# A change to a kernel

A Trainium2 kernel in raw Bass. Each change is traced through the code before it is run; then its result is given, and at the end why.

## The inputs

From the reference program:

~~~python
D_MODEL = 2048
BATCH = 1
SEQ = 256
DEPTH = 1
DEC_BATCH = 1
DEC_SEQ = 32
PAST_LEN = 128
CHUNK = 64
HEAD_DIM = 64
H_A = 12
KV_A = 4
H_IDX = 8
D_IDX = 64
TOPK_MAX = 256
H_B = 10
KV_B = 2
WINDOW = 128
B_PREV = WINDOW // CHUNK
H_C = 10
C_PREV = 8
C_REACH = C_PREV * CHUNK
C_MAX_REL = 256
D_MIX = (H_A + H_B + H_C) * HEAD_DIM
D_FF = 5504
N_BUCKETS = 32
T5_MAX_DIST = 1024
EPS = 1e-6
NEG = -1e30
ATTN_SCALE = HEAD_DIM ** -0.5
IDX_SCALE = (H_IDX * D_IDX) ** -0.5
SPLIT_WIDTHS = (H_A * HEAD_DIM, KV_A * HEAD_DIM, KV_A * HEAD_DIM, H_IDX * D_IDX, D_IDX, H_IDX,
                H_B * HEAD_DIM, KV_B * HEAD_DIM, KV_B * HEAD_DIM,
                H_C * HEAD_DIM, H_C * HEAD_DIM, H_C * HEAD_DIM)
D_IN = sum(SPLIT_WIDTHS)
kernel_name = 'hybrid_streaming_encoder_step'
_drawn_inputs = setup_inputs
def setup_inputs(seed: int = 0) -> dict:
    key = jax.random.key(seed)
    ks = jax.random.split(key, 20)
    nrm = lambda k, shape, s: jax.random.normal(k, shape, jnp.float32) * s
    n_b = min(WINDOW, PAST_LEN)
    n_c = min(C_REACH, PAST_LEN)
    return {
        'x_prompt': nrm(ks[0], (BATCH, SEQ, D_MODEL), 1.0),
        'x_sample': nrm(ks[1], (DEC_BATCH, DEC_SEQ, D_MODEL), 1.0),
        'cache_a_k': nrm(ks[2], (DEPTH, DEC_BATCH, PAST_LEN, KV_A, HEAD_DIM), 1.0),
        'cache_a_v': nrm(ks[3], (DEPTH, DEC_BATCH, PAST_LEN, KV_A, HEAD_DIM), 1.0),
        'cache_a_kidx': nrm(ks[4], (DEPTH, DEC_BATCH, PAST_LEN, D_IDX), 1.0),
        'cache_b_k': nrm(ks[5], (DEPTH, DEC_BATCH, n_b, KV_B, HEAD_DIM), 1.0),
        'cache_b_v': nrm(ks[6], (DEPTH, DEC_BATCH, n_b, KV_B, HEAD_DIM), 1.0),
        'cache_c_k': nrm(ks[7], (DEPTH, DEC_BATCH, n_c, H_C, HEAD_DIM), 1.0),
        'cache_c_v': nrm(ks[8], (DEPTH, DEC_BATCH, n_c, H_C, HEAD_DIM), 1.0),
        'w_in': nrm(ks[9], (DEPTH, D_MODEL, D_IN), D_MODEL ** -0.5),
        'w_out': nrm(ks[10], (DEPTH, D_MIX, D_MODEL), D_MIX ** -0.5),
        'qk_norm': 1.0 + nrm(ks[11], (DEPTH, 6, HEAD_DIM), 0.01),
        'sinks': nrm(ks[12], (DEPTH, H_B), 0.5),
        'c_rel_bias': nrm(ks[13], (DEPTH, 2 * C_MAX_REL + 1, H_C), 0.1),
        't5_rel_bias': nrm(ks[14], (N_BUCKETS, H_A + H_B), 0.1),
        'norm_gains': 1.0 + nrm(ks[15], (DEPTH, 3, D_MODEL), 0.01),
        'w_ffn_gate': nrm(ks[16], (DEPTH, 2, D_MODEL, D_FF), D_MODEL ** -0.5),
        'w_ffn_up': nrm(ks[17], (DEPTH, 2, D_MODEL, D_FF), D_MODEL ** -0.5),
        'w_ffn_down': nrm(ks[18], (DEPTH, 2, D_FF, D_MODEL), D_FF ** -0.5),
    }
def setup_inputs(seed=0):
    import zlib
    import numpy as np
    out = dict(_drawn_inputs(seed))
    spreads = {}
    factors = {'qk_norm': 5.254, 'sinks': 8.0, 'c_rel_bias': 7.729, 't5_rel_bias': 4.903}
    for name, (base, spread) in spreads.items():
        noise = np.random.default_rng([zlib.crc32(name.encode()), seed]).standard_normal(out[name].shape)
        drawn = base * np.exp(spread * noise) if base else spread * noise
        out[name] = __import__('jax').numpy.asarray(drawn.astype(out[name].dtype))
    for name, factor in factors.items():
        out[name] = (out[name] * factor).astype(out[name].dtype)
    return out
~~~

## The kernel

This version passes the check below. Parts that the changes do not touch are left out, as marked.

~~~python
from contextlib import ExitStack
import numpy as np
import concourse.bass as bass
from concourse import mybir
ALU = mybir.AluOpType
ACT = mybir.ActivationFunctionType
AX_X = mybir.AxisListType.X
F32 = mybir.dt.float32
F32R = mybir.dt.float32r
P = 128
HD = 64
CHUNK = 64
H_A, KV_A, H_IDX, H_B, KV_B, H_C = 12, 4, 8, 10, 2, 10
# ... lines 14 to 30 left out
class Phase:
    def __init__(self, name, strips, tiles, n0, ld0, **more):
        self.name, self.strips, self.tiles, self.n0, self.ld0 = name, strips, tiles, n0, ld0
        self.more = more
def plan_phases(d_tiles, f_tiles):
    phases, n, ld = [], 0, 0
    thirds = [f_tiles - 2 * (f_tiles // 3), f_tiles // 3, f_tiles // 3]
    def add(name, strips, tiles, **more):
        nonlocal n, ld
        phases.append(Phase(name, strips, tiles, n, 0 if name == "wo" else ld, **more))
        n += strips
        ld += 0 if name == "wo" else strips
# ... lines 43 to 52 left out
            add("wo", d_tiles, 16)
# ... lines 54 to 57 left out
def encoder_step(nc, xp, xs, cak, cav, caki, cbk, cbv, cck, ccv, w_in, w_out, qk_norm, sinks, c_bias, t5_bias,
# ... lines 59 to 67 left out
    assert T_P == 2 * P and T_S == 32 and PAST == P and w_out.shape[1] == 16 * P
# ... lines 69 to 73 left out
    o_ka = o_qa + H_A * HD
# ... lines 75 to 79 left out
    o_kb = o_qb + H_B * HD
# ... lines 81 to 86 left out
    with ctx:
        def sb(name, shape, dt=F32, scope=ctx):
            return scope.enter_context(nc.sbuf_tensor(name, shape, dt))
        def sem(name):
            return ctx.enter_context(nc.semaphore(name))
# ... lines 92 to 94 left out
        raw = [sb(f"raw{s}", [P, 16, P]) for s in range(2)]
# ... lines 96 to 149 left out
        with ExitStack() as scope:
# ... lines 151 to 153 left out
            t5_rows = sb("t5_rows", [T5_BUCKETS, H_A + H_B], F32, scope)
# ... lines 155 to 157 left out
            vec_t5 = sb("vec_t5", [H_A + H_B, VEC], F32, scope)
# ... lines 159 to 170 left out
        q_scale = sb("q_scale", [P, 12])
        w_tok = sb("w_tok", [P, 3, H_IDX])
        top8 = sb("top8", [P, 8])
        CACHE_TILES = [(cache_rows[:, 0, :], kt_a[:, 0, T_P:T_P + PAST]), (cache_rows[:, 1, :], kt_a[:, 1, T_P:T_P + PAST]),
                       (cache_rows[:, 2, :], kt_i[:, T_P:T_P + PAST]), (cache_rows[:, 3, :], kt_b[:, T_P:T_P + PAST])]
        CACHE_TILES += [(cache_rows[:, 4 + i, :], kc_cache[:, i, :]) for i in range(5)]
        psum = [ctx.enter_context(nc.psum_tensor(f"bank{b}", [P, 512], F32)) for b in range(8)]
        bank_w = psum[0:2]
        bank_s = psum[2:4]
        bank_t = psum[4:6]
        bank_o = psum[6]
        bank_m = psum[7]
        vec_dram = nc.dram_tensor("bias_vectors", (H_A + H_B + H_C, VEC), F32, kind="Internal").ap()
        ld = [sem("strip_loaded0"), sem("strip_loaded1")]
        ld_wo = [sem("wo_strip_loaded0"), sem("wo_strip_loaded1")]
        hi_rdy = sem("w_hi_ready")
        lo_rdy = sem("w_lo_ready")
        used = sem("strip_multiplied")
        evac = sem("product_read")
        part_used = sem("wo_strip_half_multiplied")
        x_in = [sem(f"x_loaded{c}") for c in range(4)]
        xs_in = sem("x_sample_loaded")
        gains_in = sem("gains_loaded")
        small_in = sem("small_inputs_loaded")
        cache_in = sem("cache_rows_loaded")
        vcache_in = sem("v_cache_loaded")
        pool_built = sem("pool_constants_cleared")
        consts = sem("constants_built")
# ... lines 199 to 227 left out
        s_add = sem("scores_biased")
# ... lines 229 to 265 left out
        def strip_no(ph, j, s):
            return j * 2 + (ph.n0 + s)
        def buf(ph, s):
            return (ph.n0 + s) % 2
        def loaded(ph, j, s):
            return j * 32 + ((ph.ld0 + s) // 2 * 32 + (32 if buf(ph, s) else 16))
        def half_tiles(ph, half):
            return (slice(0, 8), slice(8, ph.tiles))[half ^ (ph.name == "wo")]
        def following(ph, j, s):
            if ph.name == "prep" and j * 2 + s == ph.strips - 1:
# ... lines 276 to 278 left out
            if isinstance(j, int) and j == ph.strips // 2 - 1 and ph.name != "prep":
                return (ph.next, 0, 0) if ph.next else None
            return ph, j + 1, 0
        def bodies(eng, ph, body, peel_first=False, strips=2):
            count = ph.strips // strips
# ... lines 284 to 286 left out
            with eng.Fori(start, count - 1) as i:
# ... lines 288 to 316 left out
        def misc_bank(m):
            return bank_o if isinstance(m, int) and m in PREP_MISC and m % 2 == 0 else bank_m
# ... lines 319 to 331 left out
        phase = {p.name: p for p in phases if p.name not in ("up", "down")}
# ... lines 333 to 342 left out
            return [group * 6 + u for u in ((0, 1), (2,), (3, 4, 5))[part]] if v >= 2 else []
        def run_sums(v):
            if v < 2 or v % 3 == 1 or v > 9:
                return None
            p = 1 if v % 3 == 0 else 0
            body = 4 + v // 3 if p else 5 + v // 3
            return MISC_A0 + 2 + (body - 5) * 2 + p, body, p
        def run_tile(body, p):
            return (PAIR_TILE["b"] if p else PAIR_TILE["c"]) + 4 if body == 4 else body - 5 + 3 * p
        def run_strip(x):
            return (phase["a"], x // 2, x % 2) if x < 6 else (phase["wo"], (x - 6) // 2, x % 2)
        def s_slot(U, u):
            return (U + u) % 4 if isinstance(U, int) and U >= RUN0 else u % 2
        def wo_bank(j, s):
            return (bank_m, bank_s[1])[s] if isinstance(j, int) and j == 1 else None
        def split_no(ph, j, s, half):
            if ph.name == "wo" and isinstance(j, int) and j == 1:
                return strip_no(ph, 1, 0) * 2 + (1 + s + 2 * half)
            return strip_no(ph, j, s) * 2 + (half + 1)
        def a_squares(b, p):
            return b * 2 + (5 + p + 1)
        def copied_by_act(k):
            return k % 2 == 1
        def scale_col(p, r):
            return 4 * p + 2 * r if r < 2 else 8 + 2 * p
        @block.sync
        def _(sp):
            sp.dma_start(xrow[0:T_S, 2, :], xs[0]).then_inc(xs_in, 16)
            def load_x(c):
                cols = slice(c * D // 4, (c + 1) * D // 4)
                sp.dma_start(xrow[:, 0:2, cols], xp[0, :, cols].rearrange("(t p) c -> p t c", p=P)).then_inc(x_in[c], 16)
            def pieces(ph, j, s):
                half = [slice(0, 8), slice(8, ph.tiles)]
                m = ph.more
                if ph.name == "up":
                    w = (w_gate if s == 0 else w_up)[0, m["ffn"]].rearrange("(k p) n -> p k n", p=P)
                    col = bass.ds(j * P + m["f0"] * P, P)
                    return [(raw[buf(ph, s)][:, k, :], w[:, k, col]) for k in half]
                if ph.name == "down":
                    f0, f1 = m["f0"], m["f0"] + m["size"]
                    w = w_down[0, m["ffn"], f0 * P:f1 * P].rearrange("(k p) n -> p k n", p=P)
                    col = bass.ds(j * 2 * P + s * P, P)
                    return [(raw[buf(ph, s)][:, k, :], w[:, k, col]) for k in half]
                w = w_in[0].rearrange("(k p) n -> p k n", p=P)
                if ph.name == "prep":
                    t = j * 2 + s
                    starts = [o_qi + i * P for i in range(4)] + [o_ki] + [o_ka + i * P for i in range(4)] + [o_kb, o_vb]
                    return [(raw[buf(ph, s)][:, k, :], w[:, k, starts[t]:starts[t] + P]) for k in half]
                raise AssertionError(ph.name)
            def w_in_cols(ph, s, cols):
                w = w_in[0].rearrange("(k p) n -> p k n", p=P)
                r = raw[buf(ph, s)]
# ... lines 395 to 397 left out
            def load(ph, j, s, what=None, landed=None):
                n = strip_no(ph, j, s)
                if not (isinstance(n, int) and n < 2):
                    sp.wait_ge(lo_rdy, n * 2 - 2)
                for dst, src in what or pieces(ph, j, s):
                    sp.dma_start(dst, src).then_inc(landed or ld[buf(ph, s)], 16)
            for ph in phases:
                if ph.name in ("up", "down"):
                    first = 1 if ph.n0 == 0 else 0
                    if first:
# ... lines 408 to 415 left out
                        for c in range(2):
                            sp.dma_start(qk_rows[:, c * HD:(c + 1) * HD], qk_norm[0]).then_inc(small_in, 16)
                        sp.dma_start(t5_rows[:, :], t5_bias).then_inc(small_in, 16)
                        sp.dma_start(hot[:, :], onehot).then_inc(small_in, 16)
                        sp.dma_start(c_rows[:, :, :], c_bias[0, 0:VEC].rearrange("(b p) h -> p b h", p=P)).then_inc(small_in, 16)
                        sp.dma_start(sink_rows[:, :, :].rearrange("p a b -> p (a b)"), bass.AP(sinks.tensor, 0, [[0, P], [1, H_B]])).then_inc(small_in, 16)
                        sp.dma_start(cache_rows[:, 0:2, :].rearrange("p t c -> p (t c)"), cak[0, 0].rearrange("t h d -> t (h d)")).then_inc(cache_in, 16)
                        for c in range(2):
                            sp.dma_start(cache_rows[:, 2, c * HD:(c + 1) * HD], caki[0, 0]).then_inc(cache_in, 16)
                        sp.dma_start(cache_rows[:, 3, :], cbk[0, 0].rearrange("t h d -> t (h d)")).then_inc(cache_in, 16)
                        sp.dma_start(cache_rows[:, 4:9, :].rearrange("p t c -> p (t c)"), cck[0, 0].rearrange("t h d -> t (h d)")).then_inc(cache_in, 16)
                        sp.dma_start(v_a[:, 2, :], cav[0, 0].rearrange("t h d -> t (h d)")).then_inc(vcache_in, 16)
                        sp.dma_start(v_b[:, 2, :], cbv[0, 0].rearrange("t h d -> t (h d)")).then_inc(vcache_in, 16)
                    with sp.Fori(first, ph.strips // 2) as j:
                        load(ph, j, 0)
                        load(ph, j, 1)
                elif ph.name == "prep":
                    for t in range(ph.strips):
                        load(ph, t // 2, t % 2)
                elif ph.name == "cb":
                    with sp.Fori(0, 5) as i:
                        load(ph, i * 2, 0, w_in_cols(ph, 0, [bass.ds(i * P + o_kc, P)]))
                        load(ph, i * 2, 1, w_in_cols(ph, 1, [bass.ds(i * P + o_qc, P)]))
                        load(ph, i * 2 + 1, 0, w_in_cols(ph, 0, [bass.ds(i * HD + o_qb, HD), bass.ds(i * HD + (o_qb + 5 * HD), HD)]))
                        load(ph, i * 2 + 1, 1, w_in_cols(ph, 1, [bass.ds(i * P + o_vc, P)]))
                elif ph.name == "a":
                    with sp.Fori(0, 3) as i:
                        for s in range(2):
                            c = o_qa + s * 6 * HD
                            load(ph, i, s, w_in_cols(ph, s, [bass.ds(i * HD + c, HD), bass.ds(i * HD + (c + 3 * HD), HD)]))
                else:
                    wo = w_out[0]
                    def wo_loads(j, ph=ph):
                        for s in range(2):
                            sp.wait_ge(lo_rdy, strip_no(ph, j, s) * 2 - 2)
                            col = bass.ds(j * 2 * P + s * P, P)
                            for g in range(2):
                                for c in range(2):
                                    r = (6 * g + 3 * c) * HD
                                    sp.dma_start(raw[buf(ph, s)][c * HD:(c + 1) * HD, 3 * g:3 * g + 3, :],
                                                 wo[r:r + 3 * HD, col].rearrange("(k p) n -> p k n", p=HD)).then_inc(ld_wo[s], 16)
                            for c in range(2):
                                r = (H_A + 5 * c) * HD
                                sp.dma_start(raw[buf(ph, s)][c * HD:(c + 1) * HD, 6:11, :],
                                             wo[r:r + 5 * HD, col].rearrange("(k p) n -> p k n", p=HD)).then_inc(ld_wo[s], 16)
                            r = (H_A + H_B) * HD
                            sp.dma_start(raw[buf(ph, s)][:, 11:16, :],
                                         wo[r:r + 5 * P, col].rearrange("(k p) n -> p k n", p=P)).then_inc(ld_wo[s], 16)
                    wo_loads(0)
                    wo_loads(1)
                    sp.wait_ge(lo_rdy, split_no(ph, 1, 0, 1))
                    with sp.Fori(2, ph.strips // 2) as j:
                        wo_loads(j)
        WO_LOADS = 7
        @block.tensor
        def _(pe):
            def products(ph, j, s, rhs, ks, n, first_k, last_k, when=None, bank=None):
                for k in ks:
                    if when:
                        when(k)
                    hi, lo = rhs(k)
                    b = buf(ph, s)
                    out = (bank or bank_w[b])[:, 0:NT]
                    pe.matmul(out, w_hi[b][:, k, :], hi, start=(k == first_k), stop=False)
                    pe.matmul(out, w_hi[b][:, k, :], lo, start=False, stop=False)
                    mm = pe.matmul(out, w_lo[b][:, k, :], hi, start=False, stop=(k == last_k))
                return mm
            def strip(ph, j, s, rhs, when=None, part=(0, None)):
                n = strip_no(ph, j, s)
# ... lines 485 to 487 left out
                if a < 8:
                    if a == 0:
                        pe.wait_ge(lo_rdy, n * 2 + 1)
                    mm = products(ph, j, s, rhs, range(a, min(b, 8)), n, 0, ph.tiles - 1, when)
                if b > 8:
                    if a <= 8:
                        pe.wait_ge(lo_rdy, n * 2 + 2)
# ... lines 495 to 508 left out
            def x_norm(index):
                pe.wait_ge(acc_rdy, DT * (index + 1))
                misc_begin([0, 1, MISC_END][index])
                if index == 0:
                    for rows, cols in ((P, slice(0, P)), (P, slice(P, T_P)), (T_S, slice(T_P, NT))):
                        mm = pe.matmul(bank_m[:, cols], mean_d[0:rows, :], sumsq[0:rows, cols], start=True, stop=True)
                    mm.then_inc(m_done, 1)
                    return
                pe.matmul(bank_m[:, 0:NT], mean_d[:, :], sumsq[:, :], start=True, stop=True).then_inc(m_done, 1)
# ... lines 518 to 536 left out
            def settled():
                pe.sem_inc(pe_passed, 1)
            def scores(U, r, b, q, kt, paired):
                if not (paired and b == 1) and not (isinstance(U, int) and U < 1):
                    pe.wait_ge(s_add, U)
                if r == 2:
                    settled()
                for c in range(2):
                    half = slice(c * HD, (c + 1) * HD)
                    mm = pe.matmul(bank_s[c][0:ROWS[r], b * T_P:b * T_P + NKEY[r]], q[half, TOK[r]],
                                   kt[half, KEY0[r]:KEY0[r] + NKEY[r]], start=True, stop=True)
                mm.then_inc(qk_done, 1)
            def turn_p(U, r, b, slot):
# ... lines 550 to 553 left out
                if r == 2:
                    settled()
# ... lines 556 to 619 left out
                piece(3)
                tp(4)
                tp(5)
                set_sums(*sums)
                for u in range(3, 6):
                    pv(u)
            def last_bodies():
                order = [11, 12, 13, 14, 15, 8, 9, 10, 6, 7, 0, 3, 1, 4, 2, 5]
                def wo(j, s, first, last):
                    ph, ks = phase["wo"], order[first:last]
                    n, bank = strip_no(ph, j, s), wo_bank(j, s)
                    if first == 0:
                        if bank is None:
                            pe.wait_ge(evac, n - 1)
                        elif s == 0:
                            pe.wait_ge(m_free, MISC_END)
                        else:
                            pe.wait_ge(s_add, 8 * 6)
                        pe.wait_ge(lo_rdy, split_no(ph, j, s, 0))
                    def when(k):
                        if k == order[8]:
                            pe.wait_ge(lo_rdy, split_no(ph, j, s, 1))
                    mm = products(ph, j, s, o_rhs, ks, n, order[0], order[-1], when, bank)
                    if last == 16:
                        mm.then_inc(used, 1)
                    return mm
                def piece(v):
                    j, k = divmod(v, 3)
                    if v < 9:
                        a, b = (0, 11, 22, 32)[k:k + 2]
                        for s in range(2):
                            lo, hi = max(a - 16 * s, 0), min(b - 16 * s, 16)
                            if lo < hi:
                                strip(phase["a"], j, s, h_rhs, part=(lo, hi))
                    elif v == 9:
                        pe.wait_ge(olo_rdy, 10)
                        wo(0, 0, 0, 8).then_inc(part_used, 1)
                    elif v == 10:
                        wo(0, 1, 0, 8).then_inc(part_used, 1)
                    elif v == 11:
                        pe.wait_ge(olo_rdy, 12)
                        wo(0, 0, 8, 12)
                        wo(0, 1, 8, 12)
                    elif v == 12:
                        pe.wait_ge(olo_rdy, 14)
                        wo(0, 0, 12, 14)
                        wo(0, 1, 12, 14)
                        wo(1, 0, 0, 5)
                    else:
                        wo(1, 0, 5, 8)
                def sc(g):
                    body, u = 4 + g // 6, g % 6
                    p, r = divmod(u, 3)
                    if r == 0:
                        pe.wait_ge(qn_rdy, body * 2 + (p + 1))
                    if g == 0:
                        pe.wait_ge(qk_rdy, body + (KEY_NORMS + 1))
                    if g == 2:
                        pe.wait_ge(kc_rdy, body + 1)
                    kt = (kt_c, kt_b)[p] if body == 4 else kt_a[:, p, :]
                    scores(RUN0 + g, r, g % 2, q_n[p], kt, True)
                def tp(g):
                    turn_p(RUN0 + g, g % 3, g % 2, s_slot(RUN0, g))
                def pv(g):
# ... lines 684 to 689 left out
                for v in range(14):
                    piece(v)
                    if v == 0:
                        pe.wait_ge(evac, phase["a"].n0)
                        turn_rows(MISC_A0, z_v, T_P)
                    for g in run_scored(v):
                        sc(g)
                    if v == 0:
                        turn_rows(MISC_A0 + 1, kt_c, T_P + PAST)
                    for g in run_outputs(v):
                        pv(g)
                    for g in run_scored(v - 1):
                        tp(g)
                    if run_sums(v):
                        m, body, p = run_sums(v)
                        set_sums(m, a_squares(body, p), False, (p,))
                wo(1, 1, 0, 3)
                pe.wait_ge(olo_rdy, 16)
                wo(0, 0, 14, 16)
                wo(0, 1, 14, 16)
                wo(1, 1, 3, 8)
                wo(1, 0, 8, 16)
                wo(1, 1, 8, 16)
                with pe.Fori(2, phase["wo"].strips // 2) as j:
                    wo(j, 0, 0, 16)
                    wo(j, 1, 0, 16)
            def prep_items(step):
                for it in PREP_ITEMS.get(step, []):
                    if it[0] == "n":
                        head_sum(misc_no[it], norm_no[it])
                    elif it[0] == "v":
                        tile, strips = {"va0": (2, 8), "va1": (3, 9), "vb": (9, 11)}[it[1]]
                        pe.wait_ge(evac, phase["prep"].n0 + strips)
                        turn_rows(misc_no[it], z_prep[:, tile, :], T_P)
                    elif it[0] == "k":
                        kt = {"ka0": kt_a[:, 0, :], "ka1": kt_a[:, 1, :], "ki": kt_i, "kb": kt_b}[it[1]]
                        if it[1] != "ki":
# ... lines 727 to 730 left out
                    elif it[0] == "w":
                        misc_begin(misc_no[it])
                        pe.wait_ge(evac, phase["prep"].n0 + 5)
# ... lines 734 to 736 left out
                    elif it[0] == "i":
                        u = it[1]
                        r, t = idx_units[u]
                        pe.wait_ge(evac, phase["prep"].n0 + 5)
                        if u >= 2:
                            pe.wait_ge(irelu, u - 1)
                        for c in range(2):
                            half = slice(c * HD, (c + 1) * HD)
                            mm = pe.matmul(psum[2 + u % 2 * 2 + c][0:ROWS[r], 0:NKEY[r]],
                                           z_prep[half, 4 + t, TOK[r]], kt_i[half, KEY0[r]:KEY0[r] + NKEY[r]],
# ... lines 747 to 767 left out
            def keep_warm(count):
                for _ in range(count):
                    pe.matmul(bank_m[:, :], warm[:, 0:P], warm, start=True, stop=True)
            def turn_others():
# ... lines 772 to 775 left out
                pe.matmul(b[0:H_A + H_B, 0:VEC], t5_rows[:, :], hot[:, :], start=True, stop=True).then_inc(start_tr, 1)
# ... lines 777 to 782 left out
                for half in range(2):
                    b = start_slot(TURNED + 3 + half)
                    for i in range(4):
                        mm = pe.transpose(b[:, i * P:(i + 1) * P], CACHE_TILES[4 * half + i][0], ident[:, :])
# ... lines 787 to 797 left out
            for i in range(8):
                pe.matmul(bank_m[:, 0:NT // 4], warm[:, 0:P], warm[:, 0:NT // 4], start=True, stop=True)
# ... lines 800 to 811 left out
            for ph in phases:
                if ph.name == "up":
# ... lines 814 to 830 left out
                    with pe.Fori(2 if ph.n0 == 0 else 1 if ph.more["first"] else 0, ph.strips // 2) as j:
                        strip(ph, j, 0, h_rhs)
                        strip(ph, j, 1, h_rhs)
                elif ph.name == "down":
# ... lines 835 to 850 left out
                    with pe.Fori(1 if final else 0, ph.strips // 2) as j:
# ... lines 852 to 855 left out
                elif ph.name == "prep":
# ... lines 857 to 859 left out
                    for t in range(2, ph.strips):
# ... lines 861 to 863 left out
                elif ph.name == "cb":
# ... lines 865 to 873 left out
                    with pe.Fori(2, 5) as i:
# ... lines 875 to 889 left out
                return paki[0, 0], saki[0, 0], 0, HD
            if name == "kb":
                return flat(pbk), flat(sbk)[P - T_S:P], 1, P
            cols = slice(int(name[2]) * P, (int(name[2]) + 1) * P)
            return flat(pak)[:, cols], flat(sak)[:, cols], 0, P
        @block.scalar
        def _(act):
            act.dma_start(gain_rows[:, :], gains[0].rearrange("g (k p) -> (g k) p", p=P)).then_inc(gains_in, 16)
            def split(at, halves=(0, 1)):
                if at is None:
                    return
                ph, j, s = at
                n = strip_no(ph, j, s)
                if 0 in halves:
                    if ph.name == "wo":
                        act.wait_ge(ld_wo[s], j * (16 * WO_LOADS) + 16 * WO_LOADS)
                    else:
                        act.wait_ge(ld[buf(ph, s)], loaded(ph, j, s))
                    if ph.name == "wo" and isinstance(j, int) and j == 1:
                        act.wait_ge(part_used, s + 1)
                    elif not (isinstance(n, int) and n < 2):
                        act.wait_ge(used, n - 1)
                elif ph.name == "wo" and isinstance(j, int) and j == 1:
                    act.wait_ge(used, n - 1)
                for half in halves:
                    k = half_tiles(ph, half)
                    b = buf(ph, s)
                    act.activation(w_hi[b][:, k, :], raw[b][:, k, :], ACT.Copy).then_inc(hi_rdy, 1)
            def h_tile(index, j):
# ... lines 919 to 922 left out
            def h_upper(index, j):
                act.activation(h_hi[:, j, :], xT[:, j, :], ACT.Copy, scale=g_cols[:, bass.ds(j + index * DT, 1)]).then_inc(hhi_rdy, 1)
            def x_norm(index):
# ... lines 926 to 929 left out
                act.activation(sd_x[:, :], bank_m[:, 0:NT], ACT.Sqrt, bias=eps[:, :]).then_inc(m_free, 1)
# ... lines 931 to 989 left out
            def prep_items(step):
                for it in PREP_ITEMS.get(step, []):
                    if it[0] == "n":
                        z, done = {"ka0": (0, 6), "ka1": (1, 7), "kb": (8, 10)}[it[1]]
                        squares(z_prep[:, z, :], phase["prep"].n0 + done)
# ... lines 995 to 1037 left out
            def last_bodies():
                for v in range(14):
# ... lines 1040 to 1047 left out
                    scored = run_scored(v)
                    if scored:
                        exps(RUN0, scored[0], v < 3 and scored[0] >= 3, 1.0 if v < 3 else -1.0)
                    if j >= 1 and k < 2:
                        out_hi((j + 3) * 6, k, run_tile(j + 3, k))
                    for g in run_scored(v - 1):
                        copy_t(RUN0, g)
                    if scored:
                        exps(RUN0, scored[1], v < 3 and scored[1] >= 3, 1.0 if v < 3 else -1.0)
                    if k == 1 and j < 3:
                        split(run_strip(2 * j + 2), (0,))
                        split(run_strip(2 * j + 2), (1,))
                        split(run_strip(2 * j + 3), (0,))
                    elif k == 1 and j == 3:
                        split((phase["wo"], 1, 0), (0,))
                        split((phase["wo"], 1, 1), (0,))
                    if run_sums(v):
                        m, body, p = run_sums(v)
                        set_deviation(m, body, False, (p,))
            def first_split(half):
                act.wait_ge((first_in, ld[0])[half], 16)
                act.activation(w_hi[0][:, 8 * half:8 * half + 8, :], raw[0][:, 8 * half:8 * half + 8, :], ACT.Copy).then_inc(hi_rdy, 1)
            act.wait_ge(warm_rdy, 1)
            act.activation(x_sd[:, :], warm[:, 0:3].bitcast(F32), ACT.Copy)
            act.wait_ge(start_cp, 1)
            for k in range(DT):
                act.wait_ge(start_tr, 2 + k)
                tile = bank_start[(1 + k) % len(bank_start)][:, 0:NT]
                act.activation(h_hi[:, k, :], tile, ACT.Copy, scale=g_cols[:, k:k + 1]).then_inc(hhi_rdy, 1)
                if copied_by_act(k):
                    act.activation(xT[:, k, :], tile, ACT.Copy).then_inc(x_cp_act, 1)
# ... lines 1079 to 1089 left out
            for ph in phases:
                if ph.name == "up":
                    F0 = sum(p.more["size"] for p in phases[:phases.index(ph)] if p.name == "up")
                    def body(j, ph=ph, F0=F0):
                        F = j + F0
                        n = strip_no(ph, j, 0)
# ... lines 1096 to 1117 left out
                elif ph.name == "down" or ph.name == "wo":
# ... lines 1119 to 1121 left out
                    def store_y(k, s):
# ... lines 1123 to 1128 left out
                        act.dma_start(yp[0].rearrange("(t p) c -> p t c", p=P)[:, :, bass.ds(k * P, P)], y_rows[:, s, 0:2, :])\
                           .then_inc(y_out[s], 16)
                        act.dma_start(ys[0][:, bass.ds(k * P, P)], y_rows[0:T_S, s, 2, :]).then_inc(y_out[s], 16)
                    def body(j, ph=ph, index=index, h_after=h_after, final=final):
                        for s in range(2):
                            if final:
                                split(following(ph, j, s))
                                if s == 1:
                                    store_y(j * 2, 0)
                                elif not (isinstance(j, int) and j == 0):
                                    store_y(j * 2 - 1, 1)
                                continue
                            if ph.name == "wo" and isinstance(j, int) and j < 2:
                                if j == 0 and s == 0:
                                    split((ph, 1, 0), (1,))
                                    split((ph, 1, 1), (1,))
                                if j == 1 and s == 1:
                                    split(following(ph, j, s))
                            else:
                                split(following(ph, j, s))
                            if h_after:
                                act.wait_ge(evac, strip_no(ph, j, s) + 1)
                                h_tile(index, j * 2 + s)
                    bodies(act, ph, body, peel_first=2 if ph.name == "wo" else final)
                    if final:
                        store_y(DT - 1, 1)
                elif ph.name == "prep":
                    def body(j, ph=ph):
                        split(following(ph, j, 0))
                        if isinstance(j, int) and j == 0:
# ... lines 1159 to 1161 left out
                    for t in range(2, ph.strips):
                        split(following(ph, t // 2, t % 2))
                        prep_items(t)
                elif ph.name == "cb":
# ... lines 1166 to 1174 left out
                    with act.Fori(2, 4) as i:
# ... lines 1176 to 1182 left out
        def _(dve):
# ... lines 1184 to 1188 left out
            def split(at, halves=(0, 1)):
                if at is None:
                    return
                ph, j, s = at
                n = strip_no(ph, j, s)
                for half in halves:
                    k = half_tiles(ph, half)
                    dve.wait_ge(hi_rdy, split_no(ph, j, s, half))
                    b = buf(ph, s)
                    dve.tensor_tensor(w_lo[b][:, k, :], raw[b][:, k, :], w_hi[b][:, k, :].bitcast(F32), ALU.subtract)\
                       .then_inc(lo_rdy, 1)
            def h_tile(index, j):
# ... lines 1201 to 1205 left out
                dve.scalar_tensor_tensor(h_lo[:, j, :], xT[:, j, :], g_cols[:, bass.ds(j + index * DT, 1)],
# ... lines 1207 to 1242 left out
            def smax(kind, body, u):
# ... lines 1244 to 1259 left out
                for c in range(2):
                    x = scale_col(p, r) + c
                    ins = dve.scalar_tensor_tensor(s_buf[slot][0:m, c, 0:n], bank_s[c][0:m, b * T_P:b * T_P + n], q_scale[0:m, x:x + 1],
                                                   bias_rev[p][0:m, c, rev], ALU.mult, ALU.add)
                ins.then_inc(s_add, 1)
                dve.wait_ge(s_add, U + (u + 1))
# ... lines 1266 to 1316 left out
            def last_bodies():
# ... lines 1318 to 1320 left out
                def part(x, half):
                    split(run_strip(x), (half,))
                def scales(m, p, body):
                    set_inverses(m, body, False, (p,))
                def whole(j, t):
                    dve.wait_ge(qn_rdy, j * 2 + (9 + t))
                    read(phase["a"].n0 + j * 2 + t, buf(phase["a"], t), z_q[t][:, :]).then_inc(evac, 1)
                for v in range(12):
                    j, k = divmod(v, 3)
                    g0, g1 = run_scored(v)
                    if k == 0 and j:
                        scales(MISC_A0 + 2 * j, 0, j + 4)
                    smax(*unit(g0))
                    if k == 1 and j:
                        scales(MISC_A0 + 1 + 2 * j, 1, j + 4)
                    smax(*unit(g1))
                    if k < 2 and j:
                        out_lo(j + 3, k, run_tile(j + 3, k))
                    if k and j < 3:
                        whole(j, k - 1)
                    inverse(*unit(g0))
                    if k == 0 and j:
                        part(2 * j + 1, 1)
                    if k == 2 and j < 3:
                        part(2 * j + 2, 1)
                    if k == 2 and j == 3:
                        split((phase["wo"], 1, 1), (0,))
                    inverse(*unit(g1))
                    if k == 1 and j < 3:
                        part(2 * j + 2, 0)
                    if k == 1 and j == 3:
                        split((phase["wo"], 1, 0), (0,))
                    if k == 2 and j < 3:
                        part(2 * j + 3, 0)
                for p in range(2):
                    out_lo(7, p, run_tile(7, p))
            def prep_items(step):
                for it in PREP_ITEMS.get(step, []):
                    if it[0] == "n":
                        finish(it[1], misc_no[it], norm_no[it])
                    elif it[0] == "s":
                        set_inverses(misc_no[it], 0, True, (0, 1))
# ... lines 1363 to 1425 left out
            def first_pair():
# ... lines 1427 to 1436 left out
                dve.tensor_scalar(rstd[:, :], bank_m[:, 0:NT], float(D), None, ALU.mult).then_inc(m_free, 1)
# ... lines 1438 to 1442 left out
            def place_others():
                n = TURNED
                start_copy(n, qk_cols[:, :], slice(0, 6))
                start_copy(n + 1, vec_t5[:, :], slice(0, VEC), slice(0, H_A + H_B))
# ... lines 1447 to 1454 left out
            for ph in phases:
                if ph.name == "up":
                    F0 = sum(p.more["size"] for p in phases[:phases.index(ph)] if p.name == "up")
                    def body(j, ph=ph, F0=F0):
                        F = j + F0
                        n = strip_no(ph, j, 0)
# ... lines 1461 to 1463 left out
                        else:
# ... lines 1465 to 1470 left out
                            read(n, buf(ph, 0), g_act[:, :]).then_inc(evac, 1)
# ... lines 1472 to 1474 left out
                            read(n + 1, buf(ph, 1), u_act[:, :]).then_inc(evac, 1)
# ... lines 1476 to 1485 left out
                elif ph.name in ("down", "wo"):
# ... lines 1487 to 1495 left out
                    def body(j, ph=ph, index=index, factor=factor, h_after=h_after, final=final):
                        for s in range(2):
                            n = strip_no(ph, j, s)
                            early = ph.name == "wo" and isinstance(j, int) and j < 2
                            if not early or (j, s) == (1, 1):
                                split(following(ph, j, s))
                            dve.wait_ge(used, n + 1)
                            dve.wait_ge(evac, n)
                            d = j * 2 + s
                            if final and not (isinstance(d, int) and d < 2):
                                dve.wait_ge(y_tr, d - 1)
                            dst = y_t[s][:, :] if final else xT[:, d, :]
                            src = (wo_bank(j, s) if early else None) or bank_w[buf(ph, s)]
                            dve.scalar_tensor_tensor(dst, src[:, 0:NT], factor, xT[:, d, :], ALU.mult, ALU.add)\
                               .then_inc(evac, 1)
                            if early and j == 0:
                                split((ph, 1, s), (1,))
                            elif h_after:
                                dve.wait_ge(evac, n + 1)
                                h_tile(index, d)
                        if early and j == 0:
                            dve.wait_ge(evac, strip_no(ph, 0, 1) + 1)
                            h_tile(index, 0)
                            h_tile(index, 1)
                    bodies(dve, ph, body, peel_first=2 if ph.name == "wo" else final)
                elif ph.name == "prep":
                    def body(j, ph=ph):
                        n = strip_no(ph, j, 0)
                        split(following(ph, j, 0))
                        if isinstance(j, int) and j == 0:
                            x_norm(1, ph.n0)
                        read(n, buf(ph, 0), z_prep[:, 4 + j * 2, :]).then_inc(evac, 1)
                        split(following(ph, j, 1))
                        read(n + 1, buf(ph, 1), z_prep[:, 4 + j * 2 + 1, :]).then_inc(evac, 1)
# ... lines 1530 to 1533 left out
                    b = buf(ph, 0)
# ... lines 1535 to 1541 left out
                    for t in range(5, ph.strips):
                        split(following(ph, t // 2, t % 2))
                        dst = z_prep[:, t - 5 if t < 9 else t - 1, :]
                        read(ph.n0 + t, buf(ph, t % 2), dst).then_inc(evac, 1)
                        dve.wait_ge(evac, ph.n0 + t + 1)
                        prep_items(t)
                elif ph.name == "cb":
                    zs = [z_k, z_q[0], z_q[1], z_v]
                    for t in range(4):
                        split(following(ph, t // 2, t % 2))
                        read(ph.n0 + t, buf(ph, t % 2), zs[t][:, :]).then_inc(evac, 1)
                        dve.wait_ge(evac, ph.n0 + t + 1)
                        prep_items(11 + t)
                    def body(i, ph=ph):
                        n = i * 4 + ph.n0
                        m = i * MISC_CB + (MISC_CB0 - MISC_CB)
                        def whole(t):
# ... lines 1559 to 1564 left out
                            read(n + t, buf(ph, t % 2), zs[t][:, :]).then_inc(evac, 1)
# ... lines 1566 to 1570 left out
                    with dve.Fori(2, 4) as i:
# ... lines 1572 to 1576 left out
        def _(pool):
# ... lines 1578 to 1587 left out
            def settled():
                pool.sem_inc(pool_passed, 1)
# ... lines 1590 to 1595 left out
            pool.dma_start(vec_dram[0:H_A + H_B, :], vec_t5[:, :]).then_inc(vec_out, 16)
            pool.dma_start(vec_dram[H_A + H_B:H_A + H_B + H_C, :], vec_c[:, :]).then_inc(vec_out, 16)
            pool.wait_ge(vec_out, 32)
            def windows(first, step, count, apart):
                return bass.AP(vec_dram.tensor, first * VEC, [[step * VEC, count], [1, P], [apart * VEC, 2], [1, T_P]])
            win = {"c": windows(H_A + H_B, 2, 5, 1), "b": windows(H_A, 1, 5, 5),
                   "a0": windows(0, 1, 3, 3), "a1": windows(6, 1, 3, 3)}
            def load_bias(kind, at, p, body):
                if not (isinstance(body, int) and body == 0):
                    pool.wait_ge(s_add, body * 6 + (3 * p - 3))
                    settled()
                pool.dma_start(bias_rev[p][:, :, :], win[kind][at]).then_inc(bias_ld[p], 16)
                if kind in "bc":
                    pool.wait_ge(bias_ld[p], body * 16 + 16)
                    settled()
                    if kind == "b":
                        pool.memset(bias_rev[p][CHUNK:P, :, T_P - CHUNK:T_P], NEG).then_inc(window_msk, 1)
                        pool.wait_ge(window_msk, body + 1)
                        settled()
                    pool.memset(bias_rev[p][0:CHUNK, :, 0:CHUNK], NEG).then_inc(bias_rdy, 1)
                    pool.wait_ge(bias_rdy, body * 2 + (p + 1))
                    settled()
            def place_c_cache(i):
                pool.tensor_copy(kt_c[:, T_P:T_P + PAST], kc_cache[:, i, :]).then_inc(kc_rdy, 1)
                pool.wait_ge(kc_rdy, i + 1)
                settled()
                pool.dma_start(v_c[:, 2, :], ccv_t[:, bass.ds(i * P, P)]).then_inc(vc_ld, 16)
            ccv_t = ccv[0, 0].rearrange("t h d -> t (h d)")
            def place_q(b, p, n_done, number, gain):
                z = z_q[p]
                square(z, 1 + p, n_done, number)
                if not (isinstance(b, int) and b == 0):
                    pool.wait_ge(qk_done, b * 6 + (3 * p - 3))
                    settled()
                pool.tensor_scalar(q_n[p][:, :], z[:, :], qk_cols[:, gain:gain + 1], ATTN_SCALE, ALU.mult, ALU.mult).then_inc(qn_rdy, 1)
                pool.wait_ge(qn_rdy, b * 2 + (p + 1))
                settled()
            def square(z, which, n_done, number):
                pool.wait_ge(evac, n_done)
                settled()
                pool.tensor_tensor(sq_set[which], z[:, :], z[:, :], ALU.mult).then_inc(set_sq, 1)
                pool.wait_ge(set_sq, number)
                settled()
            def store_v(m, v, cols, prompt, sample, first):
                pool.wait_ge(m_free, m + 1)
                settled()
                pool.dma_start(prompt.rearrange("(t p) c -> p t c", p=P), v[:, first:2, cols]).then_inc(v_out, 16)
                pool.dma_start(sample, v[0:T_S, 3, cols]).then_inc(v_out, 16)
            def store_k(m, prompt, sample, first, width):
                pool.wait_ge(m_free, m + 1)
                settled()
# ... lines 1647 to 1649 left out
            def store_c(m, i):
                cols = bass.ds(i * P, P)
# ... lines 1652 to 1672 left out
            def attend(body, nxt, at, turn, project):
# ... lines 1674 to 1685 left out
                if nxt and nxt[0] == "c":
                    pool.wait_ge(pv_done, U + 3)
                    settled()
                    place_c_cache(at)
                if nxt:
                    load_bias(nxt[1], at, 1, b)
                if project == "a":
                    place_q(b, 1, b * 2 + (a_ph.n0 - 10 + 2), a_squares(b, 1), 0)
            attend(0, ("c", "b"), 1, MISC_CB0, "cb")
            with pool.Fori(1, 4) as i:
                attend(i, ("c", "b"), i + 1, i * MISC_CB + MISC_CB0, "cb")
            attend(4, ("a0", "a1"), 0, MISC_A0, "a")
            with pool.Fori(5, 7) as i:
                attend(i, ("a0", "a1"), i - 4, None, "a")
            pool.wait_ge(misc_out, 64)
            pool.wait_ge(v_out, 32 * (VOUT_PREP + 5))
            pool.wait_ge(k_out, 32 * (KOUT_PREP + 5))
_INS = ["x_prompt", "x_sample", "cache_a_k", "cache_a_v", "cache_a_kidx", "cache_b_k", "cache_b_v", "cache_c_k", "cache_c_v",
        "w_in", "w_out", "qk_norm", "sinks", "c_rel_bias", "t5_rel_bias", "norm_gains", "w_ffn_gate", "w_ffn_up", "w_ffn_down"]
def kernel(**inputs):
    import concourse.bacc as bacc
    from concourse.bass_utils import run_bass_kernel_spmd
    nc = bacc.Bacc("TRN2", target_bir_lowering=False, num_devices=1)
    arrays, args = {}, []
    def add_input(name, a):
        a = np.ascontiguousarray(a)
        arrays[f"in_{name}"] = a
        args.append(nc.dram_tensor(f"in_{name}", a.shape, mybir.dt.from_np(a.dtype), kind="ExternalInput").ap())
# ... lines 1714 to 1730 left out
~~~

## The check

Each version is built for the chip and then run in the instruction-level simulator with its race detector on. The run must end, and the outputs must be finite and agree with the reference within bounds. A version can fail by a data race, a semaphore race, a deadlock, NaN or inf, wrong values, a read of memory that it has not written, or a refusal by the build. The simulator fills memory that was never written with NaN and refuses most reads of bytes that still belong to an earlier tile. The race detector takes semaphore waits and drains, with what follows from them, as order. Queue order serves between TensorE's matmuls and transposes, except in the row-tile case below; on another engine it does not order a compute instruction's write after an earlier compute instruction's read, whatever the distance. It also counts as data races, when nothing orders them, two engines on one PSUM bank and 32-partition quadrant, reads included; two matmuls from different row tiles of one tiling mode into one bank and quadrant; and two Pool instructions in which different Q7 cores both read or both write the same 16 partitions, the cores being counted from each operand's start partition. A wait on an engine's compute instruction covers its earlier compute instructions. Most reads of SBUF or PSUM bytes last written under another tensor's name are refused, padding included.

## Change 1, to the kernel above

~~~diff
--- before.py
+++ after.py
@@ -354,10 +354,8 @@
         def s_slot(U, u):
             return (U + u) % 4 if isinstance(U, int) and U >= RUN0 else u % 2
         def wo_bank(j, s):
-            return (bank_m, bank_s[1])[s] if isinstance(j, int) and j == 1 else None
+            return bank_m if isinstance(j, int) and (j, s) == (1, 0) else None
         def split_no(ph, j, s, half):
-            if ph.name == "wo" and isinstance(j, int) and j == 1:
-                return strip_no(ph, 1, 0) * 2 + (1 + s + 2 * half)
             return strip_no(ph, j, s) * 2 + (half + 1)
         def a_squares(b, p):
             return b * 2 + (5 + p + 1)
@@ -631,10 +629,8 @@
                     if first == 0:
                         if bank is None:
                             pe.wait_ge(evac, n - 1)
-                        elif s == 0:
+                        else:
                             pe.wait_ge(m_free, MISC_END)
-                        else:
-                            pe.wait_ge(s_add, 8 * 6)
                         pe.wait_ge(lo_rdy, split_no(ph, j, s, 0))
                     def when(k):
                         if k == order[8]:
@@ -659,14 +655,14 @@
                     elif v == 11:
                         pe.wait_ge(olo_rdy, 12)
                         wo(0, 0, 8, 12)
-                        wo(0, 1, 8, 12)
+                        wo(0, 1, 8, 10)
                     elif v == 12:
                         pe.wait_ge(olo_rdy, 14)
                         wo(0, 0, 12, 14)
-                        wo(0, 1, 12, 14)
-                        wo(1, 0, 0, 5)
+                        wo(0, 1, 10, 14)
+                        wo(1, 0, 0, 2)
                     else:
-                        wo(1, 0, 5, 8)
+                        wo(1, 0, 2, 5)
                 def sc(g):
                     body, u = 4 + g // 6, g % 6
                     p, r = divmod(u, 3)
@@ -703,13 +699,12 @@
                     if run_sums(v):
                         m, body, p = run_sums(v)
                         set_sums(m, a_squares(body, p), False, (p,))
-                wo(1, 1, 0, 3)
+                wo(1, 0, 5, 8)
                 pe.wait_ge(olo_rdy, 16)
                 wo(0, 0, 14, 16)
                 wo(0, 1, 14, 16)
-                wo(1, 1, 3, 8)
                 wo(1, 0, 8, 16)
-                wo(1, 1, 8, 16)
+                wo(1, 1, 0, 16)
                 with pe.Fori(2, phase["wo"].strips // 2) as j:
                     wo(j, 0, 0, 16)
                     wo(j, 1, 0, 16)
@@ -1060,7 +1055,6 @@
                         split(run_strip(2 * j + 3), (0,))
                     elif k == 1 and j == 3:
                         split((phase["wo"], 1, 0), (0,))
-                        split((phase["wo"], 1, 1), (0,))
                     if run_sums(v):
                         m, body, p = run_sums(v)
                         set_deviation(m, body, False, (p,))
@@ -1141,7 +1135,7 @@
                             if ph.name == "wo" and isinstance(j, int) and j < 2:
                                 if j == 0 and s == 0:
                                     split((ph, 1, 0), (1,))
-                                    split((ph, 1, 1), (1,))
+                                    split((ph, 1, 1))
                                 if j == 1 and s == 1:
                                     split(following(ph, j, s))
                             else:
@@ -1343,8 +1337,6 @@
                         part(2 * j + 1, 1)
                     if k == 2 and j < 3:
                         part(2 * j + 2, 1)
-                    if k == 2 and j == 3:
-                        split((phase["wo"], 1, 1), (0,))
                     inverse(*unit(g1))
                     if k == 1 and j < 3:
                         part(2 * j + 2, 0)
@@ -1509,7 +1501,7 @@
                             dve.scalar_tensor_tensor(dst, src[:, 0:NT], factor, xT[:, d, :], ALU.mult, ALU.add)\
                                .then_inc(evac, 1)
                             if early and j == 0:
-                                split((ph, 1, s), (1,))
+                                split((ph, 1, s), (0, 1)[1 - s:])
                             elif h_after:
                                 dve.wait_ge(evac, n + 1)
                                 h_tile(index, d)
~~~

### Trace

1. The hunks in order.
 - `wo_bank`: strip (1,1) loses `bank_s[1]` (bank 3) and falls to `bank_w[buf]`; (1,0) keeps `bank_m` (bank 7).
 - `split_no`: the special `lo_rdy`/`hi_rdy` numbering for wo j=1 goes.
 - PE `wo`: the `s_add` 48 wait goes; (1,1) takes `evac` n-1.
 - PE pieces 11 to 13 and the tail: new k ranges.
 - ACT `last_bodies`: the early first-half split of (1,1) goes.
 - ACT wo body: (1,1) is split whole after the second half of (1,0).
 - DVE `last_bodies`: the early first half of (1,1) goes.
 - DVE wo body: `(0, 1)[1 - s:]` halves.

2. The DVE slice. s=0: `(0,1)[1:]` = (1,), the second half of (1,0). s=1: `(0,1)[0:]` = (0,1), both halves of (1,1). The order of lo increments becomes (1,0)h0, (1,0)h1, (1,1)h0, (1,1)h1. Let N = strip_no(wo,1,0) = n0+2. The plain formula gives 2N+1, 2N+2, 2N+3, 2N+4, which matches. ACT order: (1,0)h0 in `last_bodies` at v=10, then (1,0)h1, (1,1)h0, (1,1)h1. This matches for `hi_rdy`.

3. K coverage per strip on PE. (0,0): 0-8, 8-12, 12-14, 14-16. (0,1): 0-8, 8-10, 10-14, 14-16. (1,0): 0-2 at v=12, 2-5 at v=13, 5-8, 8-16. (1,1): 0-16. All sixteen appear once each. `start` falls on order[0]=11 and `stop` on order[15]=5.

4. Are olo tiles ready for each range? Order: 11,12,13,14,15,8,9,10 | 6,7,0,3 | 1,4 | 2,5. (0,1) 8-10 at v=11 uses 6,7 under `olo_rdy` 12; 10-14 uses 0,3,1,4 under 14. Both fewer than before at each point. (1,0) in the earlier pieces uses only the first eight, guarded by 10. (1,0) 8-16 and (1,1) come after `olo_rdy` 16. Closed.

5. Halves. `half_tiles` for wo gives half 0 = slice(8,16), half 1 = slice(0,8). The first eight of the order (8 to 15) lie in half 0; order[8]=6 is the first in half 1, and `when` waits there. For (1,1) in one call, first==0 waits lo for half 0 (2N+3), and k=6 waits 2N+4. For (1,0), 2N+1 then 2N+2.

6. Which weight buffers? strip_no(wo,1,0)=n0+2 and n0 is even by the two-strip layout, so (1,0) shares w_hi[0] with (0,0) and (1,1) shares w_hi[1] with (0,1). (1,0)h0 is split while (0,0) k 0-7 still use half 1: ACT waits `part_used` s+1 = 1, given by `wo(0, 0, 0, 8)` at v=9. The first eight of the order occupy tiles 8 to 15, which are half 0, so overwriting half 0 is safe. DVE's lo write waits hi 2N+1, which follows that wait.

7. (1,1) whole split on ACT: halves (0,1), j==1, 0 in halves. Waits `ld_wo[1]` at 1*112+112=224, then `part_used` s+1=2. The `elif` for `used` n-1 is attached to `0 in halves` being false, so with both halves present it is skipped. Question: does half 1 of w_hi[1] (tiles 0 to 7) get overwritten while (0,1) still multiplies from tiles 6,7,0,3,1,4,2,5? The needed condition is `used` covering (0,1), which is n0+2 increments, where n for (1,1) is n0+3 and n-1 = n0+2.

8. What else precedes on ACT? Immediately before is `split((ph, 1, 0), (1,))`, whose branch waits `used` >= n-1 with n=n0+2, so n0+1: (0,0) finished. (0,0) finishes at `wo(0, 0, 14, 16)`; PE then issues `wo(0, 1, 14, 16)`, whose `used` is n0+2. So (0,1) may be unfinished when ACT has passed n0+1. Between the two ACT writes stand the activation of (1,0)h1 and the one of (1,1)h0, with waits on `ld_wo[1]` 224 and `part_used` 2 only.

9. Does any wait in this chain imply (0,1) finished? `ld_wo[1]` 224 is the DMA for raw[1], second load. `wo_loads(1)` for s=1 waits `lo_rdy` >= strip_no*2-2 = 2(n0+3)-2 = 2n0+4, which is the lo split of (0,1), DVE work; it needs no `used` of (0,1). `part_used` 2 follows only `wo(0, 1, 0, 8)`. Neither covers k 8-16 of (0,1). No semaphore orders ACT's write of w_hi[1][:, 0:8, :] after PE's reads for order[14:16] = tiles 2 and 5, which the last `wo(0, 1, 14, 16)` makes after its `used` n0+1 increment by (0,0).

10. Is the wait hidden elsewhere? ACT's later (j=0, s=0) steps with `h_after` come after these splits: `act.wait_ge(evac, strip_no(ph, j, s) + 1)` sits below the `if`. So it cannot help. In the earlier code `split((ph, 1, 1), (1,))` took the `elif` with `used` n0+2; the merged call drops it. On DVE the w_lo[1] half 1 write comes after `dve.wait_ge(used, n + 1)` for s=1, n=n0+1, that is n0+2, so the lo side is ordered. The fault is on w_hi[1] only.

11. Timing: the six last matmuls of (0,1) against ACT, which first writes [128, 8·128] twice. At about a microsecond each, the PE would usually have read tiles 2 and 5 already, so values may stay right. Between these two engines the race detector takes only semaphore waits and drains, with what follows from them, as order, and none orders this pair, so luck in time does not close it.

12. Bank side: (1,1) in bank_w[1] waits `evac` n-1 = n0+2, which is (0,1) read by DVE (evac count n0+2 after (0,1)). Ordered. DVE reads `wo_bank(1,1)` None → `bank_w[1]`, matching. For deadlock: PE (1,0) 8-16 needs lo 2N+2, given by DVE after (0,0) evac; (1,1) needs 2N+3 after (0,1) evac, whose products are already issued. DVE's h_tile on j=0 follows. SP's `split_no(ph, 1, 0, 1)` = 2N+2 only gates loads for j>=2; then `wo_loads(2)` s=0 waits lo 2(n0+4)-2 = 2N+2, raw[0] fully read; s=1 waits 2N+4. No cycle appears.

13. Weighing: numbering, banks, k ranges and progress all close. The one fault is w_hi[1] tiles 0 to 7, written by ACT with no wait on `used` n0+2 while PE's last (0,1) matmuls may still read tiles 2 and 5. It is unordered on every schedule, though its data effect is only possible. The forecast is a data race.

Verdict before the run: it fails with a data race (chance of passing: 5 in 100).

### Result

The version failed with a data race.

~~~text
RaceCondition: Single-core race (core 0)
WRITE(w_hi0) without proper synchronization with prior op READ(w_hi0) which is PE instruction #8718, but this WRITE is only synchronized with PE instructions through #8716.
Prior Instruction I-4328 :  PE Matmult out=[dt.float32@bank0_set:[[512, 128], [1, 288]]] in=[dt.float32r@o_lo_set+576:[[4608, 128], [1, 288]], dt.float32r@w_hi0_set+256:[[2048, 128], [1, 128]]] start_tensor_calc=False stop_tensor_calc=False tile_size=(128, 128) tile_position=(0, 0) 
Current Instruction I-6678 : ACT Activation out=[dt.float32r@w_hi0_set:[[2048, 128], [1, 1024]]] in=[dt.float32@raw0_set:[[2048, 128], [1, 1024]], 0, 1, 0] func=ActivationFunctionType.Copy  update:S[w_hi_ready]++1
~~~

## Trying a fix

Steps 7 to 9 found this fault. The ACT write is the second half of (1,1), tiles 0 to 7. PE #8718 reads tile 2 (`w_hi0_set+256`) for (0,1). Step 6's parity is wrong: `prep` has 11 strips, so s=1 uses buffer 0. That half needs the `used` wait.

~~~diff
--- before.py
+++ after.py
@@ -1136,5 +1136,6 @@
                                 if j == 0 and s == 0:
                                     split((ph, 1, 0), (1,))
-                                    split((ph, 1, 1))
+                                    split((ph, 1, 1), (0,))
+                                    split((ph, 1, 1), (1,))
                                 if j == 1 and s == 1:
                                     split(following(ph, j, s))
~~~

The second call takes the `elif` and waits `used` n0+2, after the last read of (0,1). Its first half stays covered by `part_used` 2. Both halves keep their order, so the `hi_rdy` numbers still match DVE and PE. The added wait could stall ACT, but PE issues (0,1)'s last products after `olo_rdy` 16, independent of these splits. The remaining risk is a second race in a left-out line, which seems small. Chance of passing: 93 in 100.

The patched version passed the check.

The run confirms that the detector finds no race once the second half takes the `elif`; the patched version was not run on a chip. The patch cures the fault and gives up only ACT's early write of that half. A per-half wait inside ACT's `split` is another place to mend. The fix's argument for the parity, that `prep` has 11 strips, also needs even strip counts in the other phases, partly set in left-out plan lines; the message's `w_hi0` and `bank0` bear the parity out.

## Why change 1 failed

The rule is the check's: another engine's read must be ordered before an overwrite by semaphore waits or drains, or by what follows from them. Before the change, `split((ph, 1, 1), (1,))` was a call of its own, and its `elif` supplied that wait.

On a chip the engines are independent and nothing orders this write either. Two earlier ACT activations, about 1 µs each by the Trainium skill's ScalarE page, probably outlast the six matmuls, so damage is possible but unlikely; neither version was run on a chip.

The trace in hindsight. Steps 7 to 9 decided it: the skipped `elif`, then `used` n0+1 against the needed n0+2.

Step 6, "n0 is even by the two-strip layout", is false, as the message's `w_hi0` shows for (0,1): n0 is odd, so (1,0) is in `w_hi[1]` and (1,1) in `w_hi[0]`. Steps 7, 9, 10 and 13 carry the swap ("w_hi[1]", "raw[1]", "w_lo[1]": index 0 is right), as does step 12: "bank_w[1]" is `bank_w[0]` and "raw[0] fully read" is raw[1].

Step 4, "Both fewer than before at each point", is false for v=12: `wo(0, 1, 10, 14)` takes four tiles against two before.

The first result bears out step 11's conclusion that luck in time does not close the race; whether the values would stay right, its one doubt, neither run shows. The patched version's pass agrees with steps 12 and 13, which found no deadlock and no second fault.

To carry over. When two half-buffer calls are merged into one, check which branch's waits the merged call takes, and whether each half's last reader is still covered before the overwrite.
